# A change to a kernel

A Trainium2 kernel in Tile for eight cores. Each change is traced through the code before it is run; then its result is given, and at the end why.

## The inputs

From the reference program:

~~~python
D_MODEL = 1024
BATCH = 1
SEQ = 1024
DEPTH = 1
MEM_LEN = 256
HG_HEADS = 4
HG_DK = 128
HG_DV = 128
HG_WIDTH = HG_HEADS * HG_DV
HG_CHUNK = 64
SG_GROUPS = 4
SG_DIM = 128
SG_WIDTH = SG_GROUPS * SG_DIM
SG_CHUNK = 128
MIX_WIDTH = HG_WIDTH + SG_WIDTH
IN_WIDTH = 4 * HG_WIDTH + 2 * SG_WIDTH
X_HEADS = 4
X_HEAD_DIM = D_MODEL // X_HEADS
D_FF = 2816
ALPHA = (2.0 * DEPTH) ** 0.25
BETA = (8.0 * DEPTH) ** -0.25
LN_EPS = 1e-5
kernel_name = "hybrid_hgrn2_sgu_macaron_deepnorm"
_drawn_inputs = setup_float32
def setup_float32(seed: int = 0) -> dict:
    key = jax.random.key(0)
    ks = iter(jax.random.split(key, 48))
    L = DEPTH
    def nrm(shape, scale):
        return jax.random.normal(next(ks), shape, jnp.float32) * scale
    def gain(shape):
        return 1.0 + nrm(shape, 0.05)
    def bias(shape):
        return nrm(shape, 0.01)
    d_in = D_MODEL ** -0.5
    f_in = D_FF ** -0.5
    return {
        "x": nrm((BATCH, SEQ, D_MODEL), 1.0),
        "mem": nrm((BATCH, MEM_LEN, D_MODEL), 1.0),
        "ffn1_w_gate": nrm((L, D_MODEL, D_FF), d_in),
        "ffn1_w_up": nrm((L, D_MODEL, D_FF), d_in),
        "ffn1_w_down": nrm((L, D_FF, D_MODEL), f_in * BETA),
        "ln1_g": gain((L, D_MODEL)),
        "ln1_b": bias((L, D_MODEL)),
        "w_in": nrm((L, D_MODEL, IN_WIDTH), d_in),
        "hg_lb_logits": nrm((DEPTH + 1, HG_HEADS, HG_DK), 0.5),
        "hg_norm_g": gain((L, HG_DV)),
        "sg_ln_g": gain((L, SG_GROUPS, SG_DIM)),
        "sg_ln_b": bias((L, SG_GROUPS, SG_DIM)),
        "sg_w_s": nrm((L, SG_GROUPS, SG_CHUNK, SG_CHUNK), SG_CHUNK ** -0.5),
        "sg_b_s": gain((L, SG_GROUPS, SG_CHUNK)),
        "w_out": nrm((L, MIX_WIDTH, D_MODEL), (MIX_WIDTH ** -0.5) * BETA),
        "ln2_g": gain((L, D_MODEL)),
        "ln2_b": bias((L, D_MODEL)),
        "mem_ln_g": gain((L, D_MODEL)),
        "mem_ln_b": bias((L, D_MODEL)),
        "xa_w_q": nrm((L, D_MODEL, D_MODEL), d_in),
        "xa_w_k": nrm((L, D_MODEL, D_MODEL), d_in),
        "xa_w_v": nrm((L, D_MODEL, D_MODEL), d_in * BETA),
        "xa_w_o": nrm((L, D_MODEL, D_MODEL), d_in * BETA),
        "ln3_g": gain((L, D_MODEL)),
        "ln3_b": bias((L, D_MODEL)),
        "ffn2_w_gate": nrm((L, D_MODEL, D_FF), d_in),
        "ffn2_w_up": nrm((L, D_MODEL, D_FF), d_in),
        "ffn2_w_down": nrm((L, D_FF, D_MODEL), f_in * BETA),
        "ln4_g": gain((L, D_MODEL)),
        "ln4_b": bias((L, D_MODEL)),
    }
def setup_float32(seed=0):
    import zlib
    import numpy as np
    out = dict(_drawn_inputs(seed))
    spreads = {}
    factors = {'ln1_b': 4.805,
     'hg_norm_g': 5.016,
     'sg_ln_g': 7.085,
     'sg_ln_b': 30.206,
     'sg_b_s': 5.238,
     'ln2_b': 5.637,
     'mem_ln_g': 8.0,
     'mem_ln_b': 41.0,
     'ln3_b': 5.657,
     'ln4_b': 5.86}
    for name, (base, spread) in spreads.items():
        noise = np.random.default_rng([zlib.crc32(name.encode()), seed]).standard_normal(out[name].shape)
        drawn = base * np.exp(spread * noise) if base else spread * noise
        out[name] = __import__('jax').numpy.asarray(drawn.astype(out[name].dtype))
    for name, factor in factors.items():
        out[name] = (out[name] * factor).astype(out[name].dtype)
    return out
def setup_inputs():
    return {k: jnp.asarray(v).astype(jnp.bfloat16) for k, v in setup_float32(0).items()}
~~~

## The kernel

This version passes the check below. Parts that the changes do not touch are left out, as marked.

~~~python
import numpy as np
from concourse import bass, mybir
from concourse.libnrt import PhysicalAddress, get_dma_mask_from_physical, logical_to_physical_core_id
F32 = mybir.dt.float32
BF16 = mybir.dt.bfloat16
U16 = mybir.dt.uint16
AF = mybir.ActivationFunctionType
OP = mybir.AluOpType
AX = mybir.AxisListType
P = 128
KB = 8
KORD = (4, 5, 6, 0, 7, 1, 2, 3)
D = 1024
ALPHA = 2.0 ** 0.25
EPS = 1e-5
EPS_R = EPS / (ALPHA * ALPHA)
BIG = 1e34
def input_shard_spec():
    tok2 = ("core_a", "core_b")
    all8 = ("core_a", "core_b", "hbm")
    return {
        "x": (None, tok2, None),
        "ffn1_w_gate": (None, None, "hbm"),
        "ffn1_w_up": (None, None, "hbm"),
        "ffn1_w_down": (None, "hbm", None),
        "ffn2_w_gate": (None, None, "hbm"),
        "ffn2_w_up": (None, None, "hbm"),
        "ffn2_w_down": (None, "hbm", None),
        "xa_w_k": (None, None, all8),
        "xa_w_v": (None, None, all8),
    }
def kernel(tc, ins, outs):
    nc = tc.nc
    V, A, T, G, S = nc.vector, nc.scalar, nc.tensor, nc.gpsimd, nc.sync
    out = outs[0]
    before = np.zeros((8 * P, 8), np.float32)
# ... lines 37 to 40 left out
    with ExitStack() as st:
        cst = st.enter_context(tc.tile_pool(name="cst", bufs=1))
        wp = st.enter_context(tc.tile_pool(name="wp", bufs=10))
        act = st.enter_context(tc.tile_pool(name="act", bufs=1))
        rot = st.enter_context(tc.tile_pool(name="rot", bufs=2))
        pmm = st.enter_context(tc.tile_pool(name="pmm", bufs=4, space=bass.MemoryType.PSUM))
        py = st.enter_context(tc.tile_pool(name="py", bufs=1, space=bass.MemoryType.PSUM))
        ptr = st.enter_context(tc.tile_pool(name="ptr", bufs=2, space=bass.MemoryType.PSUM))
        def mm_bank(shape, dt=F32):
            return pmm.tile(shape, dt, tag="mm", name="mm")
        def tr_bank(shape):
            return ptr.tile(shape, BF16, tag="tr", name="tr")
        def ybank():
            return [py.tile([P, 512], F32, tag=f"y{h}", name=f"y{h}") for h in range(2)]
        COLS = ((0, 512), (512, 896), (896, 1024))
        def ypieces(y, z):
            return [y[0][:], y[1][:, 0:384], z[:, 0:P]]
        fz = cst.tile([P, 512], BF16, name="fz")
        V.memset(fz[:], 0.0)
        def fill(n):
            ps = mm_bank([P, 512])
            for i in range(n):
                m = T.matmul(ps[:], lhsT=fz[:, 0:P], rhs=fz[:], start=True, stop=True)
                if i == 0:
                    tc.keep_in_program_order(m)
        part_mine = act.tile([P, D], BF16, name="part_mine")
        part_recv = act.tile([P, D], BF16, name="part_recv")
        kv_mine = act.tile([P, 512], BF16, name="kv_mine")
        kv_all = act.tile([P, 8, 512], BF16, name="kv_all")
        be_mine = act.tile([P, 4], F32, name="be_mine")
        be_all = act.tile([P, 8, 4], F32, name="be_all")
        st_mine = act.tile([P, 2, 256], BF16, name="st_mine")
        st_all = [act.tile([P, 8, 256], BF16, name=f"st_all{i}") for i in range(2)]
        o_mine = act.tile([P, D], BF16, name="o_mine")
        o_all = act.tile([P, 7, D], BF16, name="o_all")
        cc = st.enter_context(tc.collective(
            replica_groups=[list(range(8))],
            shared_outs=[part_recv[:], kv_all[:], be_all[:], st_all[0][:], st_all[1][:], o_all[:]], sems=15))
        s_part, s_kv, s_be, s_st0, s_st1, s_h3, s_part2, *s_o = cc.sems
        region = [None]
        def order(*engines):
            if region[0] is not None:
                region[0].__exit__(None, None, None)
            region[0] = tc.manual_schedule(engines=set(engines)) if engines else None
            if engines:
                region[0].__enter__()
        PE, ACT, DVE, POOL = (mybir.EngineType.PE, mybir.EngineType.Activation, mybir.EngineType.DVE,
                              mybir.EngineType.Pool)
        order(PE)
        xin = [act.tile([P, D], BF16, tag="tmp", bufs=8, name="xin") for _ in range(2)]
        for b in range(2):
            S.dma_start(out=xin[b][:], in_=ins["x"][0, b * P:(b + 1) * P, :])
        pid_a = A.partition_id()
        pid_v = V.partition_id()
        issued, depth = [], 3
        def load(out, in_):
            d = S.dma_start(out=out, in_=in_)
            if len(issued) >= depth:
                tc.add_manual_dep(d.ins, issued[-depth].ins.name, mybir.DependencyInfo(
                    mybir.DependencyClass.Sync, mybir.DependencyReason.DATA), reason="pace")
            issued.append(d)
        def wtile():
            return wp.tile([P, 4096], BF16, tag="w", name="w")
        wg, wu, wd = ins["ffn1_w_gate"], ins["ffn1_w_up"], ins["ffn1_w_down"]
        f1_gu = []
        for p in range(6):
# ... lines 107 to 114 left out
            if p == 1:
                memt = act.tile([P, 2, D], BF16, tag="m6", name="memt")
                load(out=memt[:], in_=ins["mem"][0].rearrange("(b p) d -> p b d", p=P))
        def load_rows(w, r0, nb):
            t = wtile()
            tv = t[:].rearrange("p (b n) -> p b n", b=4)
            for b0 in range(0, nb, 2):
                b1 = min(b0 + 2, nb)
                load(out=tv[:, b0:b1, :],
                     in_=w[r0 + b0 * P:r0 + b1 * P, :].rearrange("(b p) n -> p b n", p=P))
            return tv
        def load_cols(w, c0, n):
            t = wtile()
            tv = t[:].rearrange("p (k n) -> p k n", k=KB)
            for k0 in (0, 4):
                load(out=tv[:, k0:k0 + 4, 0:n],
                     in_=w[k0 * P:(k0 + 4) * P, c0:c0 + n].rearrange("(k p) n -> p k n", p=P))
            return tv
# ... lines 133 to 135 left out
        for j, nm in enumerate(("xa_w_k", "xa_w_v")):
            load(out=wkvv[:, j], in_=ins[nm][0].rearrange("(k p) n -> p k n", p=P))
        sgw = act.tile([P, 4, P], BF16, name="sgw")
        load(out=sgw[:], in_=ins["sg_w_s"][0].rearrange("g t s -> t g s"))
        w_in = ins["w_in"][0]
        w_f = load_cols(w_in, 512, 512)
        w_iv = load_cols(w_in, 1024, 512)
# ... lines 143 to 146 left out
        w_g = load_cols(w_in, 1536, 512)
        w_o = [load_rows(ins["w_out"][0], b * 512, 4) for b in range(2)]
        w_xq = [load_cols(ins["xa_w_q"][0], b * 512, 512) for b in range(2)]
        depth = 3
        w_xo = [load_rows(ins["xa_w_o"][0], b * 512, 4) for b in range(2)]
        f2 = []
        for i in range(3):
            nb = 4 if i < 2 else 3
            f2.append((load_cols(ins["ffn2_w_gate"][0], i * 512, nb * P),
                       load_cols(ins["ffn2_w_up"][0], i * 512, nb * P)))
        f2_d = [load_rows(ins["ffn2_w_down"][0], b * P, min(4, 11 - b)) for b in (0, 4, 8)]
        ident = cst.tile([P, P], BF16, name="ident")
        G.memset(ident[:], 0.0)
        G.affine_select(out=ident[:], in_=ident[:], compare_op=OP.not_equal, fill=1.0, base=0,
                        pattern=[[-1, P]], channel_multiplier=1)
        tri = cst.tile([P, P], BF16, name="tri")
        G.memset(tri[:], 1.0)
        G.affine_select(out=tri[:], in_=tri[:], compare_op=OP.is_ge, fill=0.0, base=0,
                        pattern=[[1, P]], channel_multiplier=-1)
        ones = cst.tile([P, P], BF16, name="ones")
        G.memset(ones[:], 1.0)
        epsr = cst.tile([P, 2], F32, name="epsr")
        G.memset(epsr[:], EPS_R)
        mhalf = cst.tile([P, 4], F32, name="mhalf")
        G.memset(mhalf[:], -0.5)
        segc = cst.tile([P, 4, 8], F32, name="segc")
        G.memset(segc[:], 1.0)
        G.memset(segc[:, :, 0:1], 0.0)
        segm = cst.tile([P, 4, P], BF16, name="segm")
        G.memset(segm[:], 1.0)
        G.memset(segm[:, :, 0:1], 0.0)
        rows = cst.tile([P, P], BF16, name="rows")
        G.memset(rows[:], 0.0)
        names = [("ln1_g", 8), ("ln1_b", 8), ("ln2_g", 8), ("ln2_b", 8), ("ln3_g", 8), ("ln3_b", 8),
                 ("mem_ln_g", 8), ("mem_ln_b", 8), ("hg_lb_logits", 8), ("sg_ln_g", 4), ("sg_ln_b", 4), ("hg_norm_g", 1)]
        col = {}
        r = 0
        for nm, n in names:
            ap = ins[nm]
            if nm == "hg_lb_logits":
                src = ap.rearrange("a h d -> (a h) d")
            elif nm in ("sg_ln_g", "sg_ln_b"):
                src = ap[0]
            elif nm == "hg_norm_g":
                src = ap[0:1, :]
            else:
                src = ap[0].rearrange("(k p) -> k p", p=P)
            G.dma_start(out=rows[r:r + n, :], in_=src)
            col[nm] = r
            r += n
        bsb = act.tile([P, 4, P], BF16, name="bsb")
        G.dma_start(out=bsb[:].rearrange("p g c -> p (g c)"),
                    in_=ins["sg_b_s"][0].rearrange("g c -> (g c)").unsqueeze(0).to_broadcast([P, 512]))
        ln4r = cst.tile([1, 2, D], BF16, name="ln4r")
        G.dma_start(out=ln4r[:, 0, :], in_=ins["ln4_g"][0:1, :])
        G.dma_start(out=ln4r[:, 1, :], in_=ins["ln4_b"][0:1, :])
        ln4 = cst.tile([P, 2, D], BF16, name="ln4")
        pid_g = G.partition_id()
        bef = cst.tile([P, 8], F32, name="bef")
        G.dma_start(out=bef[:], in_=before_t[bass.ds(pid_g * P, P), :])
        xT = act.tile([P, KB, 256], BF16, tag="x4", name="xT")
        off_a = (pid_a % 2, 1 - pid_a % 2)
        off_v = (pid_v % 2, 1 - pid_v % 2)
        fill(6)
        for b in range(2):
            for hf in range(2):
                tp = tr_bank([P, 4, P])
                for k in range(4):
                    T.transpose(tp[:, k, :], xin[b][:, (hf * 4 + k) * P:(hf * 4 + k + 1) * P], ident[:])
                if hf == 0:
                    V.tensor_copy(out=xT[:, 0:4, bass.ds(off_v[1 - b] * P, P)], in_=tp[:])
                else:
                    A.copy(out=xT[:, 4:8, bass.ds(off_a[1 - b] * P, P)], in_=tp[:])
            fill(2)
        def ln_stats(y, eps, between=None):
            stt = rot.tile([P, 3, 6], F32, tag="bst", name="bst")
            for i, t in enumerate(y):
                V.bn_stats(out=stt[:, i, :], in_=t)
            mv = rot.tile([P, 2], F32, tag="mv", name="mv")
            V.bn_aggr(out=mv[:], in_=stt[:, 0:len(y), :].rearrange("p a b -> p (a b)"))
            rs = rot.tile([P, 2], F32, tag="rs", name="rs")
            V.tensor_scalar(out=mv[:, 1:2], in0=mv[:, 1:2], scalar1=eps, scalar2=None, op0=OP.add)
            G.tensor_tensor(out=rs[:, 0:1], in0=mv[:, 1:2], in1=mhalf[:, 0:1], op=OP.pow)
            if between is not None:
                between()
            V.tensor_scalar(out=rs[:, 1:2], in0=mv[:, 0:1], scalar1=rs[:, 0:1], scalar2=-1.0,
                            op0=OP.mult, op1=OP.mult)
            return mv, rs
        def ln_norm(y, mv, rs):
            n = rot.tile([P, D], BF16, tag="nrm", bufs=3, name="nrm")
            c = 512
            for t in y[1:]:
                w = t.shape[-1]
                V.tensor_scalar(out=n[:, c:c + w], in0=t, scalar1=mv[:, 0:1], scalar2=rs[:, 0:1],
                                op0=OP.subtract, op1=OP.mult)
                c += w
            A.activation(out=n[:, 0:512], in_=y[0], func=AF.Identity, scale=rs[:, 0:1], bias=rs[:, 1:2])
            return n
        def ln_out(n, gn, bn, dst, c0=0, dve=True):
            for hf in (1, 0):
                tp = tr_bank([P, 4, P])
# ... lines 248 to 258 left out
        def ln_T(y, eps, gn, bn, dst, which):
            n = ln_norm(y, *ln_stats(y, eps))
            fill(6)
            bc = []
            for hf in range(2):
                ps = mm_bank([P, 512])
                m = T.matmul(ps[:], lhsT=ones[0:1, :], rhs=ln4r[:, which, hf * 512:hf * 512 + 512], start=True, stop=True)
                tc.keep_in_program_order(m)
                bc.append(ps)
            ln_out(n, gn, bn, dst)
            for hf in range(2):
                A.copy(out=ln4[:, which, hf * 512:hf * 512 + 512], in_=bc[hf][:])
        hT = act.tile([P, 11, 256], BF16, tag="h7", name="hT")
        h1T = act.tile([P, KB, P], BF16, tag="hres", bufs=2, name="h1T")
        mT = act.tile([P, KB, 256], BF16, name="mT")
        mem_n = []
        for p in range(6):
            if p == 2:
                order(PE, ACT, DVE)
                prm = cst.tile([P, P], F32, name="prm")
                tp = tr_bank([P, 4, P])
                T.transpose(tp[:, 0, :], rows[:], ident[:])
                V.tensor_copy(out=prm[:], in_=tp[:, 0, :])
                def pc(nm, i):
                    return prm[:, col[nm] + i:col[nm] + i + 1]
            if p in (2, 3):
                my = [memt[:, p - 2, 0:512], memt[:, p - 2, 512:1024]]
                mem_n.append(ln_norm(my, *ln_stats(my, EPS)))
            if p in (3, 4):
                ln_out(mem_n[p - 3], "mem_ln_g", "mem_ln_b", mT, (p - 3) * P)
            nb = 2 if p < 5 else 1
            gp = mm_bank([P, 2, 256])
            up = mm_bank([P, 2, 256])
            for dst, j in ((gp, 0), (up, 1)):
                for b in range(nb):
                    for k in range(KB):
                        T.matmul(dst[:, b, :], lhsT=f1_gu[p][:, j, k, b * P:(b + 1) * P], rhs=xT[:, k, :],
                                 start=(k == 0), stop=(k == KB - 1))
            sg = rot.tile([P, 2, 256], F32, tag="sg", name="sg")
            A.activation(out=sg[:, 0:nb], in_=gp[:, 0:nb], func=AF.Silu)
            V.scalar_tensor_tensor(out=hT[:, 2 * p:2 * p + nb, :], in0=sg[:, 0:nb], scalar=0.5 / ALPHA,
                                   in1=up[:, 0:nb], op0=OP.mult, op1=OP.mult)
        kt = act.tile([P, 4, 4, P], BF16, tag="m6", name="kt")
        sc = act.tile([P, 4, P], BF16, name="sc")
        G.memset(kt[:], 0.0)
        G.memset(sc[:], 0.0)
        lb = cst.tile([P, 3, 4], F32, name="lb")
        lo = col["hg_lb_logits"]
        V.tensor_tensor(out=lb[:, 1, :], in0=prm[:, lo + 4:lo + 8], in1=prm[:, lo:lo + 4], op=OP.subtract)
        A.activation(out=lb[:, 2, :], in_=lb[:, 1, :], func=AF.Exp)
        V.tensor_scalar(out=lb[:, 2, :], in0=lb[:, 2, :], scalar1=1.0, scalar2=None, op0=OP.add)
        V.reciprocal(out=lb[:, 0, :], in_=lb[:, 2, :])
        V.tensor_scalar(out=lb[:, 1, :], in0=lb[:, 0, :], scalar1=-1.0, scalar2=1.0, op0=OP.mult, op1=OP.add)
        V.tensor_scalar(out=lb[:, 2, :], in0=lb[:, 1, :], scalar1=-1.0, scalar2=None, op0=OP.mult)
        sgl = act.tile([P, 4], F32, name="sgl")
        V.tensor_scalar(out=sgl[:], in0=prm[:, col["sg_ln_g"]:col["sg_ln_g"] + 4], scalar1=1.0 / ALPHA, scalar2=None,
                        op0=OP.mult)
        def ffn1_down(dst, hf, c0, first, last):
            for b in range(11):
                T.matmul(dst[:], lhsT=hT[:, b, c0:c0 + P], rhs=f1_d[b // 4][:, b % 4, hf * 512:hf * 512 + 512],
                         start=(first and b == 0), stop=(last and b == 10), skip_group_check=True)
        for hf in range(2):
            yp = mm_bank([P, 512])
            ffn1_down(yp, hf, 0, True, True)
            if hf == 0:
                A.copy(out=part_mine[:, 0:512], in_=yp[:])
            else:
                V.tensor_copy(out=part_mine[:, 512:1024], in_=yp[:])
        def to_partner(dst, src, sem):
            for arm in tc.SwitchCoreId([POOL], n=128):
                me = arm.pa.phys
                pa = PhysicalAddress.from_phys(me ^ 1)
                cc.remote_dma(dst, src, remote_sem=sem, pid=pa.pnc, routing_id=pa.rid,
                              dma_engine_mask=get_dma_mask_from_physical(me, me ^ 1))
            cc.wait_inc(sem, 16, acquire=[dst])
        to_partner(part_recv[:], part_mine[:], s_part)
        def residual(dst, c0, c1, src, t0):
            for kk in range(c0 // P, c1 // P):
                T.matmul(dst[:, kk * P - c0:(kk + 1) * P - c0], lhsT=src[:, kk, t0:t0 + P], rhs=ident[:],
                         start=(kk == c0 // P), stop=False, skip_group_check=True)
        def own(dst, c0, c1):
            for b in range(11):
                T.matmul(dst, lhsT=hT[:, b, P:2 * P], rhs=f1_d[b // 4][:, b % 4, c0:c1],
                         start=False, stop=False, skip_group_check=True)
        def add_part(dst, c0, c1):
            T.matmul(dst, lhsT=ident[:], rhs=part_recv[:, c0:c1], start=False, stop=True, skip_group_check=True)
        z = mm_bank([P, 512])
        y = ypieces(ybank(), z)
        for i in range(3):
# ... lines 348 to 354 left out
        wT = act.tile([P, 4, P], BF16, name="wT")
        tp = tr_bank([P, 4, P])
        for g in range(4):
            T.transpose(tp[:, g, :], sgw[:, g, :], ident[:])
        mv1, rs1 = ln_stats(y, EPS_R, lambda: V.tensor_tensor(
            out=wT[:], in0=tp[:], in1=tri[:].unsqueeze(1).to_broadcast([P, 4, P]), op=OP.mult))
# ... lines 361 to 369 left out
        A.copy(out=kv_mine[:], in_=kvp[:])
        def proj_T_h(ps, w, src, heads):
            for h in heads:
                for k in KORD:
                    T.matmul(ps[:, h, :], lhsT=w[:, k, h * P:(h + 1) * P], rhs=src[:, k, :],
                             start=(k == KORD[0]), stop=(k == KORD[-1]))
        def proj_T(w, src):
            ps = mm_bank([P, 4, P])
            proj_T_h(ps, w, src, range(4))
            return ps
        def proj_arriving(blocks, src):
            yb = ybank()
            started = set()
            for k in KORD:
                for first, dst, w in blocks:
                    T.matmul(dst, lhsT=w(k), rhs=src[:, k, :], start=(first and k == KORD[0]), stop=(k == KORD[-1]),
                             skip_group_check=True)
                for i, (c0, c1) in enumerate(COLS[0:2]):
                    if c0 <= k * P < c1:
                        T.matmul(yb[i][:, k * P - c0:(k + 1) * P - c0], lhsT=src[:, k, :], rhs=ident[:],
                                 start=(i not in started), stop=False, skip_group_check=True)
                        started.add(i)
            return yb
        def out_part(dst, c0, c1, w, src, kks, last):
            for kk in kks:
                T.matmul(dst, lhsT=src[:, kk, :], rhs=w[kk // 4][:, kk % 4, c0:c1],
                         start=False, stop=(last and kk == kks[-1]), skip_group_check=True)
        def out_last(yb, w, src, kks, done):
            z = mm_bank([P, 512])
            y = ypieces(yb, z)
            for i in range(2):
                out_part(y[i], *COLS[i], w, src, kks, True)
            residual(y[2], *COLS[2], done, 0)
            out_part(y[2], *COLS[2], w, src, range(KB), True)
            return y
        def proj_tok(w, src):
            ps = mm_bank([P, 512])
            for k in range(KB):
                T.matmul(ps[:], lhsT=src[:, k, :], rhs=w[:, k, :], start=(k == 0), stop=(k == KB - 1))
            return ps
        order(PE, ACT, DVE, POOL)
        sig = act.tile([P, 4, P], F32, tag="tmp", bufs=8, name="sig")
        lf = act.tile([P, 4, P], F32, tag="tmp", bufs=8, name="lf")
        kk_ = act.tile([P, 4, P], F32, name="kk_")
        bcs = act.tile([P, 4, P], F32, name="bcs")
        iv = act.tile([P, 512], BF16, name="iv")
        dke = act.tile([P, 4, P], F32, tag="tmp", bufs=8, name="dke")
        kdT = act.tile([P, 4, P], BF16, name="kdT")
        bm_ = act.tile([P, 4, 4, 32], F32, tag="tmp", bufs=8, name="bm_")
        es = [act.tile([P, 4, P], F32, tag="ke", bufs=4, name="ke") for _ in range(4)]
        eb = act.tile([P, 4, P], F32, tag="tmp", bufs=8, name="eb")
        qh = act.tile([P, 4, P], BF16, name="qh")
        qt = act.tile([P, 4, P], BF16, name="qt")
        kd = act.tile([P, 4, P], BF16, name="kd")
        vg = act.tile([P, 4, P], F32, tag="tmp", bufs=8, name="vg")
        uT = act.tile([P, 4, P], F32, tag="tmp", bufs=8, name="uT")
        rp = mm_bank([P, 4, P])
        T.matmul(rp[:].rearrange("p g t -> p (g t)"), lhsT=ones[:], rhs=wT[:].rearrange("p g t -> p (g t)"),
                 start=True, stop=True)
        fp = mm_bank([P, 4, P])
        yb = proj_arriving([(h == 0, fp[:, h, :], lambda k, h=h: w_f[:, k, h * P:(h + 1) * P]) for h in range(4)], h1T)
        sgb = act.tile([P, 4, P], F32, name="sgb")
        for g in range(4):
            V.scalar_tensor_tensor(out=sgb[:, g, :], in0=rp[:, g, :], scalar=pc("sg_ln_b", g), in1=bsb[:, g, :],
                                   op0=OP.mult, op1=OP.add)
        ivp = proj_tok(w_iv, h1T)
        qp = proj_T(w_q, h1T)
        A.activation(out=sig[:], in_=fp[:], func=AF.Tanh, scale=0.5)
        V.tensor_scalar(out=sig[:], in0=sig[:], scalar1=0.5, scalar2=0.5, op0=OP.mult, op1=OP.add)
        for hh in range(2):
            hs = slice(2 * hh, 2 * hh + 2)
            for h in (2 * hh, 2 * hh + 1):
                V.tensor_scalar(out=lf[:, h, :], in0=sig[:, h, :], scalar1=lb[:, 1, h:h + 1], scalar2=lb[:, 0, h:h + 1],
                                op0=OP.mult, op1=OP.add)
            A.activation(out=lf[:, hs, :], in_=lf[:, hs, :], func=AF.Ln)
        for hh in range(2):
            hs = slice(2 * hh, 2 * hh + 2)
            V.tensor_tensor_scan(out=bcs[:, hs, :].rearrange("p h t -> p (h t)"),
                                 data0=segm[:, hs, :].rearrange("p h t -> p (h t)"),
                                 data1=lf[:, hs, :].rearrange("p h t -> p (h t)"), initial=0.0, op0=OP.mult, op1=OP.add)
        for h in range(4):
            G.tensor_scalar(out=kk_[:, h, :], in0=sig[:, h, :], scalar1=lb[:, 2, h:h + 1], scalar2=lb[:, 1, h:h + 1],
                            op0=OP.mult, op1=OP.add)
        V.tensor_copy(out=be_mine[:], in_=bcs[:, :, P - 1])
        inc = cc.remote_dma_broadcast_einops(be_all[:], be_mine[:], remote_sem=s_be, repeat="R p f -> S p R f")
# ... lines 455 to 457 left out
        def ke_sub(E, i):
            n = 32 * (i + 1)
            E.tensor_tensor(out=es[i][:, :, 0:n], in0=bcs[:, :, 0:n], in1=mid[:, :, i:i + 1].to_broadcast([P, 4, n]),
                            op=OP.subtract)
        def ke_exp(i):
            n = 32 * (i + 1)
            A.activation(out=es[i][:, :, 0:n], in_=es[i][:, :, 0:n], func=AF.Exp, scale=-1.0)
        def ke_mul(i):
            n = 32 * (i + 1)
            V.scalar_tensor_tensor(out=kt[:, i, :, 0:n], in0=es[i][:, :, 0:n], scalar=BIG, in1=kk_[:, :, 0:n],
                                   op0=OP.min, op1=OP.mult)
        ke_sub(V, 3)
        ke_sub(V, 2)
        G.tensor_tensor(out=bm_[:], in0=b4, in1=mid.unsqueeze(3).to_broadcast([P, 4, 4, 32]), op=OP.subtract)
        ke_sub(G, 1)
        ke_sub(G, 0)
        for hh in range(2):
            hs = slice(2 * hh, 2 * hh + 2)
            for h in (2 * hh, 2 * hh + 1):
                A.activation(out=dke[:, h, :], in_=bcs[:, h, :], func=AF.Exp, scale=-1.0, bias=bcs[:, h, P - 1:P])
            V.tensor_tensor(out=kdT[:, hs, :], in0=dke[:, hs, :], in1=kk_[:, hs, :], op=OP.mult)
        A.copy(out=iv[:], in_=ivp[:])
        vp = mm_bank([P, 512])
        for k0 in (0, 4):
# ... lines 482 to 485 left out
            for h in (k0 // 2, k0 // 2 + 1):
                T.transpose(tp[:, h % 2, :], kdT[:, h, :], ident[:])
            V.tensor_copy(out=kd[:, hs, :], in_=tp[:])
        uu = mm_bank([P, 4, P])
        proj_T_h(uu, w_u, h1T, (0,))
        upp = mm_bank([P, 4, P])
        for h in range(4):
            T.matmul(upp[:, h, :], lhsT=kd[:, h, :], rhs=iv[:, h * P:(h + 1) * P], start=True, stop=True)
        A.activation(out=bm_[:], in_=bm_[:], func=AF.Exp)
        A.activation(out=eb[:], in_=bcs[:], func=AF.Exp)
        for i, sem in enumerate((s_st0, s_st1)):
            A.copy(out=st_mine[:, i, :], in_=upp[:, 2 * i:2 * i + 2, :].rearrange("p h d -> p (h d)"))
            inc = cc.remote_dma_broadcast_einops(st_all[i][:], st_mine[:, i, :], remote_sem=sem, repeat="R p f -> S p R f")
# ... lines 499 to 501 left out
        proj_T_h(uu, w_u, h1T, (1,))
        gp = proj_tok(w_g, h1T)
        for i in (3, 2, 1, 0):
            ke_exp(i)
        V.scalar_tensor_tensor(out=qt[:], in0=bm_[:].rearrange("p h i t -> p h (i t)"), scalar=BIG, in1=qp[:],
                               op0=OP.min, op1=OP.mult)
        bmk = act.tile([P, 4, 8], F32, name="bmk")
        pre = act.tile([P, 4, 8], F32, name="pre")
        wgt = act.tile([P, 4, 8], F32, name="wgt")
        V.tensor_tensor(out=bmk[:], in0=be_all[:].rearrange("p c h -> p h c"),
                        in1=bef[:].unsqueeze(1).to_broadcast([P, 4, 8]), op=OP.mult)
        V.tensor_tensor_scan(out=pre[:].rearrange("p h c -> p (h c)"), data0=segc[:].rearrange("p h c -> p (h c)"),
                             data1=bmk[:].rearrange("p h c -> p (h c)"), initial=0.0, op0=OP.mult, op1=OP.add)
        V.tensor_tensor(out=pre[:], in0=pre[:, :, 7:8].to_broadcast([P, 4, 8]), in1=pre[:], op=OP.subtract)
        A.activation(out=wgt[:], in_=pre[:], func=AF.Exp)
        V.tensor_tensor(out=qh[:], in0=eb[:], in1=qp[:], op=OP.mult)
        for i in (3, 2, 1, 0):
            ke_mul(i)
        V.tensor_tensor(out=wgt[:], in0=wgt[:], in1=bef[:].unsqueeze(1).to_broadcast([P, 4, 8]), op=OP.mult)
        scp = mm_bank([P, 4, P])
        for h in range(4):
            for i in range(4):
                T.matmul(scp[:, h, 32 * i:32 * i + 32], lhsT=kt[:, i, h, :], rhs=qt[:, h, 32 * i:32 * i + 32],
                         start=True, stop=True)
        proj_T_h(uu, w_u, h1T, (2, 3))
        gt = act.tile([P, 512], F32, tag="tmp", bufs=8, name="gt")
        gs_ = act.tile([P, 4, P], F32, tag="tmp", bufs=8, name="gs_")
        ub = act.tile([P, 4, P], F32, tag="tmp", bufs=8, name="ub")
        ug = act.tile([P, 4, P], F32, tag="tmp", bufs=8, name="ug")
        sq = act.tile([P, 4, P], F32, tag="tmp", bufs=8, name="sq")
        vst = act.tile([P, 4, 6], F32, name="vst")
        vmv = act.tile([P, 4, 2], F32, name="vmv")
        vrs = act.tile([P, 4], F32, name="vrs")
        vn = act.tile([P, 4, P], BF16, name="vn")
        us = act.tile([P, 7, 4, P], BF16, tag="h7", name="us")
        ss = act.tile([P, 4], F32, name="ss")
        rr = act.tile([P, 4], F32, name="rr")
        oa = act.tile([P, 4, P], BF16, name="oa")
        mixT = act.tile([P, 8, P], BF16, name="mixT")
        A.activation(out=vg[:], in_=vp[:].rearrange("p (g c) -> p g c", g=4), func=AF.Gelu_apprx_tanh)
        A.activation(out=gt[:], in_=gp[:], func=AF.Tanh, scale=0.5)
        A.activation(out=uT[:], in_=uu[:], func=AF.Gelu_apprx_tanh)
        V.copy_predicated(out=sc[:], mask=tri[:].bitcast(U16).unsqueeze(1).to_broadcast([P, 4, P]), data=scp[:])
        for g in range(4):
            V.bn_stats(out=vst[:, g, :], in_=vg[:, g, :])
        for g in range(4):
            V.bn_aggr(out=vmv[:, g, :], in_=vst[:, g, :])
        V.tensor_scalar(out=vrs[:], in0=vmv[:, :, 1], scalar1=EPS, scalar2=None, op0=OP.add)
        G.tensor_tensor(out=vrs[:], in0=vrs[:], in1=mhalf[:], op=OP.pow)
        ops = [mm_bank([P, 2, P]) for _ in range(2)]
        for h in range(4):
            T.matmul(ops[h // 2][:, h % 2, :], lhsT=sc[:, h, :], rhs=iv[:, h * P:(h + 1) * P], start=(h % 2 == 0),
                     stop=False, skip_group_check=True)
        def scaled_states(pr_, engines):
            for n, e in enumerate(engines):
                c, h = n // 2, 2 * pr_ + n % 2
                src, w = st_all[pr_][:, c, (n % 2) * P:(n % 2 + 1) * P], wgt[:, h, c:c + 1]
                if e == "A":
                    A.activation(out=us[:, c, h, :], in_=src, func=AF.Copy, scale=w)
                else:
                    (G if e == "G" else V).tensor_scalar(out=us[:, c, h, :], in0=src, scalar1=w, scalar2=None, op0=OP.mult)
        def add_states(pr_):
            for c in range(7):
                for h in (2 * pr_, 2 * pr_ + 1):
                    T.matmul(ops[pr_][:, h % 2, :], lhsT=qh[:, h, :], rhs=us[:, c, h, :], start=False, stop=(c == 6),
                             skip_group_check=True)
        def squares(pr_):
            for h in (2 * pr_, 2 * pr_ + 1):
                A.activation(out=sq[:, h, :], in_=ops[pr_][:, h % 2, :], func=AF.Square, accum_out=ss[:, h:h + 1])
        def rms(pr_):
            hs = slice(2 * pr_, 2 * pr_ + 2)
            V.tensor_scalar(out=rr[:, hs], in0=ss[:, hs], scalar1=1.0 / P, scalar2=EPS, op0=OP.mult, op1=OP.add)
            G.tensor_tensor(out=rr[:, hs], in0=rr[:, hs], in1=mhalf[:, hs], op=OP.pow)
        def gate(pr_):
            for h in (2 * pr_, 2 * pr_ + 1):
                V.scalar_tensor_tensor(out=oa[:, h, :], in0=ops[pr_][:, h % 2, :], scalar=rr[:, h:h + 1],
                                       in1=gs_[:, h, :], op0=OP.mult, op1=OP.mult)
        def to_mix(pr_):
            tp = tr_bank([P, 2, P])
            for h in (2 * pr_, 2 * pr_ + 1):
                T.transpose(tp[:, h % 2, :], oa[:, h, :], ident[:])
            V.tensor_scalar(out=mixT[:, 2 * pr_:2 * pr_ + 2, :], in0=tp[:], scalar1=pc("hg_norm_g", 0),
                            scalar2=0.5 / ALPHA, op0=OP.mult, op1=OP.mult)
        fill(4)
        scaled_states(0, "VAVVAVAVVAVAVA")
        add_states(0)
        fill(2)
        for g in range(4):
            G.tensor_scalar(out=vn[:, g, :], in0=vg[:, g, :], scalar1=vmv[:, g, 0:1], scalar2=vrs[:, g:g + 1],
                            op0=OP.subtract, op1=OP.mult)
        G.tensor_tensor(out=ub[:], in0=uT[:], in1=sgb[:], op=OP.mult)
        for g in range(4):
            A.activation(out=ug[:, g, :], in_=uT[:, g, :], func=AF.Copy, scale=sgl[:, g:g + 1])
        scaled_states(1, "VVAVVVAVVVAVVA")
        V.scalar_tensor_tensor(out=gs_[:].rearrange("p h d -> p (h d)"), in0=gt[:], scalar=1.0, in1=gp[:],
                               op0=OP.add, op1=OP.mult)
        add_states(1)
        sp = mm_bank([P, 4, P])
        for g in range(4):
            T.matmul(sp[:, g, :], lhsT=vn[:, g, :], rhs=wT[:, g, :], start=True, stop=True)
        squares(0)
        squares(1)
        rms(0)
        V.tensor_tensor(out=ug[:], in0=sp[:], in1=ug[:], op=OP.mult)
        rms(1)
        V.scalar_tensor_tensor(out=mixT[:, 4:8, :], in0=ub[:], scalar=1.0 / ALPHA, in1=ug[:], op0=OP.mult, op1=OP.add)
        fill(3)
        A.activation(out=epsr[:, 1:2], in_=epsr[:, 0:1], func=AF.Exp)
        y0, y1 = yb[0][:], yb[1][:, 0:384]
        gate(0)
        out_part(y0, *COLS[0], w_o, mixT, (4, 5, 6, 7), False)
        to_mix(0)
        gate(1)
        out_part(y1, *COLS[1], w_o, mixT, (4, 5, 6, 7), False)
        to_mix(1)
        out_part(y0, *COLS[0], w_o, mixT, (0, 1), False)
        out_part(y1, *COLS[1], w_o, mixT, (0, 1), False)
        y = out_last(yb, w_o, mixT, (2, 3), h1T)
        h2T = act.tile([P, KB, P], BF16, tag="hres", bufs=2, name="h2T")
        ln_T(y, EPS_R, "ln2_g", "ln2_b", h2T, 0)
        order(PE, ACT, DVE)
        qT = act.tile([P, 8, P], BF16, tag="tmp", bufs=8, name="qT")
        mx = act.tile([P, 4], F32, name="mx")
        sm = act.tile([P, 4], F32, name="sm")
        pr = act.tile([P, 4, 256], BF16, tag="tmp", bufs=8, name="pr")
        pn = act.tile([P, 4, 256], BF16, tag="tmp", bufs=8, name="pn")
        pT = act.tile([P, 4, 2, P], BF16, tag="tmp", bufs=8, name="pT")
        oT = act.tile([P, 8, P], BF16, tag="tmp", bufs=8, name="oT")
        def q_head(h):
            ps = mm_bank([P, 2, P])
            for e in range(2):
                j = 2 * (h % 2) + e
                for k in KORD:
                    T.matmul(ps[:, e, :], lhsT=w_xq[h // 2][:, k, j * P:(j + 1) * P], rhs=h2T[:, k, :],
                             start=(k == KORD[0]), stop=(k == KORD[-1]))
            A.activation(out=qT[:, 2 * h:2 * h + 2, :], in_=ps[:], func=AF.Copy, scale=1.0 / 16)
        def score(h):
            ps = mm_bank([P, 256])
            for e in range(2):
                T.matmul(ps[:], lhsT=qT[:, 2 * h + e, :], rhs=kv_all[:, 2 * h + e, 0:256], start=(e == 0), stop=(e == 1))
            V.tensor_reduce(out=mx[:, h:h + 1], in_=ps[:], axis=AX.X, op=OP.max, negate=True)
            return ps
        def soft(h, ps):
            A.activation(out=pr[:, h, :], in_=ps[:], func=AF.Exp, bias=mx[:, h:h + 1], accum_out=sm[:, h:h + 1])
        def norm(h):
            V.reciprocal(out=sm[:, h:h + 1], in_=sm[:, h:h + 1])
            V.tensor_scalar(out=pn[:, h, :], in0=pr[:, h, :], scalar1=sm[:, h:h + 1], scalar2=1.0 / ALPHA,
                            op0=OP.mult, op1=OP.mult)
        def p_trans(h):
            tp = tr_bank([P, 2, P])
            for mb in range(2):
                T.transpose(tp[:, mb, :], pn[:, h, mb * P:(mb + 1) * P], ident[:])
            V.tensor_copy(out=pT[:, h], in_=tp[:])
        def pv(h):
            ps = mm_bank([P, 2, P])
            for e in range(2):
                for mb in range(2):
                    T.matmul(ps[:, e, :], lhsT=kv_all[:, 2 * h + e, 256 + mb * P:256 + (mb + 1) * P],
                             rhs=pT[:, h, mb, :], start=(mb == 0), stop=(mb == 1))
            A.copy(out=oT[:, 2 * h:2 * h + 2, :], in_=ps[:])
# ... lines 662 to 691 left out
        h3T = act.tile([P, KB, P], BF16, tag="hres", bufs=2, name="h3T")
# ... lines 693 to 696 left out
        h2f = act.tile([P, 11, 256], BF16, tag="h7", name="h2f")
        def gate_up(i, src, c0):
# ... lines 699 to 709 left out
            sg = rot.tile([P, 4, P], F32, tag="sg", name="sg")
# ... lines 711 to 714 left out
        def down(dst, c0, c1, t0, first):
            for b in range(11):
                T.matmul(dst, lhsT=h2f[:, b, t0:t0 + P], rhs=f2_d[b // 4][:, b % 4, c0:c1],
                         start=(first and b == 0), stop=(first and b == 10), skip_group_check=True)
# ... lines 719 to 730 left out
        A.activation(out=epsr[:, 1:2], in_=epsr[:, 0:1], func=AF.Sqrt)
# ... lines 732 to 739 left out
        stt = rot.tile([P, 3, 6], F32, tag="bst", name="bst")
        for i in range(3):
            V.bn_stats(out=stt[:, i, :], in_=y[i])
        mv = rot.tile([P, 2], F32, tag="mv", name="mv")
        V.bn_aggr(out=mv[:], in_=stt[:].rearrange("p a b -> p (a b)"))
        rs = rot.tile([P, 2], F32, tag="rs", name="rs")
        A.activation(out=rs[:, 0:1], in_=mv[:, 1:2], func=AF.Sqrt, bias=epsr[:, 0:1])
        of = act.tile([P, D], F32, tag="x4", name="of")
        def centre(c0, c1):
            for i, (p0, p1) in enumerate(COLS):
                a, b = max(c0, p0), min(c1, p1)
                if a < b:
                    V.scalar_tensor_tensor(out=of[:, a:b], in0=y[i][:, a - p0:b - p0], scalar=mv[:, 0:1],
                                           in1=ln4[:, 0, a:b], op0=OP.subtract, op1=OP.mult)
        def scale(c0, c1):
            V.scalar_tensor_tensor(out=o_mine[:, c0:c1], in0=of[:, c0:c1], scalar=rs[:, 1:2], in1=ln4[:, 1, c0:c1],
                                   op0=OP.mult, op1=OP.add)
        centre(0, 256)
        V.reciprocal(out=rs[:, 1:2], in_=rs[:, 0:1])
# ... lines 759 to 768 left out
            def phys(r):
                return logical_to_physical_core_id(arm.logical - rank + r, arm.node_id_4)
# ... lines 771 to 791 left out
~~~

## The check

Each version is built for the chip and then run in the instruction-level simulator with its race detector on. The run must end, and the outputs must be finite and agree with the reference within bounds. A version can fail by a data race, a semaphore race, a deadlock, NaN or inf, wrong values, a read of memory that it has not written, or a refusal by the build. The simulator fills memory that was never written with NaN and refuses most reads of bytes that still belong to an earlier tile. Tile gives a tile its slot at its first write; tiles of one tag take their slots in the order in which the code first writes them, while other ready work may be reordered; a deadlock over slots is found when the kernel is built.

## Change 1, to the kernel above

~~~diff
--- before.py
+++ after.py
@@ -61,6 +61,12 @@
             ps = mm_bank([P, 512])
             for i in range(n):
                 m = T.matmul(ps[:], lhsT=fz[:, 0:P], rhs=fz[:], start=True, stop=True)
+                if i == 0:
+                    tc.keep_in_program_order(m)
+        def fill_tr(n):
+            tp = tr_bank([P, 4, P])
+            for i in range(n):
+                m = T.transpose(tp[:, i % 4, :], fz[:, 0:P], ident[:])
                 if i == 0:
                     tc.keep_in_program_order(m)
         part_mine = act.tile([P, D], BF16, name="part_mine")
@@ -178,15 +184,13 @@
         rows = cst.tile([P, P], BF16, name="rows")
         G.memset(rows[:], 0.0)
         names = [("ln1_g", 8), ("ln1_b", 8), ("ln2_g", 8), ("ln2_b", 8), ("ln3_g", 8), ("ln3_b", 8),
-                 ("mem_ln_g", 8), ("mem_ln_b", 8), ("hg_lb_logits", 8), ("sg_ln_g", 4), ("sg_ln_b", 4), ("hg_norm_g", 1)]
+                 ("mem_ln_g", 8), ("mem_ln_b", 8), ("hg_lb_logits", 8), ("hg_norm_g", 1)]
         col = {}
         r = 0
         for nm, n in names:
             ap = ins[nm]
             if nm == "hg_lb_logits":
                 src = ap.rearrange("a h d -> (a h) d")
-            elif nm in ("sg_ln_g", "sg_ln_b"):
-                src = ap[0]
             elif nm == "hg_norm_g":
                 src = ap[0:1, :]
             else:
@@ -194,9 +198,11 @@
             G.dma_start(out=rows[r:r + n, :], in_=src)
             col[nm] = r
             r += n
-        bsb = act.tile([P, 4, P], BF16, name="bsb")
-        G.dma_start(out=bsb[:].rearrange("p g c -> p (g c)"),
-                    in_=ins["sg_b_s"][0].rearrange("g c -> (g c)").unsqueeze(0).to_broadcast([P, 512]))
+        sgr = act.tile([P, 2, 512], BF16, name="sgr")
+        for i, nm in enumerate(("sg_ln_g", "sg_ln_b")):
+            G.dma_start(out=sgr[:, i, :], in_=ins[nm][0].rearrange("g c -> (g c)").unsqueeze(0).to_broadcast([P, 512]))
+        bsr = act.tile([1, 512], BF16, name="bsr")
+        G.dma_start(out=bsr[:], in_=ins["sg_b_s"][0].rearrange("g c -> (g c)").unsqueeze(0))
         ln4r = cst.tile([1, 2, D], BF16, name="ln4r")
         G.dma_start(out=ln4r[:, 0, :], in_=ins["ln4_g"][0:1, :])
         G.dma_start(out=ln4r[:, 1, :], in_=ins["ln4_b"][0:1, :])
@@ -310,9 +316,6 @@
         V.reciprocal(out=lb[:, 0, :], in_=lb[:, 2, :])
         V.tensor_scalar(out=lb[:, 1, :], in0=lb[:, 0, :], scalar1=-1.0, scalar2=1.0, op0=OP.mult, op1=OP.add)
         V.tensor_scalar(out=lb[:, 2, :], in0=lb[:, 1, :], scalar1=-1.0, scalar2=None, op0=OP.mult)
-        sgl = act.tile([P, 4], F32, name="sgl")
-        V.tensor_scalar(out=sgl[:], in0=prm[:, col["sg_ln_g"]:col["sg_ln_g"] + 4], scalar1=1.0 / ALPHA, scalar2=None,
-                        op0=OP.mult)
         def ffn1_down(dst, hf, c0, first, last):
             for b in range(11):
                 T.matmul(dst[:], lhsT=hT[:, b, c0:c0 + P], rhs=f1_d[b // 4][:, b % 4, hf * 512:hf * 512 + 512],
@@ -423,15 +426,8 @@
         kd = act.tile([P, 4, P], BF16, name="kd")
         vg = act.tile([P, 4, P], F32, tag="tmp", bufs=8, name="vg")
         uT = act.tile([P, 4, P], F32, tag="tmp", bufs=8, name="uT")
-        rp = mm_bank([P, 4, P])
-        T.matmul(rp[:].rearrange("p g t -> p (g t)"), lhsT=ones[:], rhs=wT[:].rearrange("p g t -> p (g t)"),
-                 start=True, stop=True)
         fp = mm_bank([P, 4, P])
         yb = proj_arriving([(h == 0, fp[:, h, :], lambda k, h=h: w_f[:, k, h * P:(h + 1) * P]) for h in range(4)], h1T)
-        sgb = act.tile([P, 4, P], F32, name="sgb")
-        for g in range(4):
-            V.scalar_tensor_tensor(out=sgb[:, g, :], in0=rp[:, g, :], scalar=pc("sg_ln_b", g), in1=bsb[:, g, :],
-                                   op0=OP.mult, op1=OP.add)
         ivp = proj_tok(w_iv, h1T)
         qp = proj_T(w_q, h1T)
         A.activation(out=sig[:], in_=fp[:], func=AF.Tanh, scale=0.5)
@@ -526,13 +522,12 @@
         proj_T_h(uu, w_u, h1T, (2, 3))
         gt = act.tile([P, 512], F32, tag="tmp", bufs=8, name="gt")
         gs_ = act.tile([P, 4, P], F32, tag="tmp", bufs=8, name="gs_")
-        ub = act.tile([P, 4, P], F32, tag="tmp", bufs=8, name="ub")
-        ug = act.tile([P, 4, P], F32, tag="tmp", bufs=8, name="ug")
         sq = act.tile([P, 4, P], F32, tag="tmp", bufs=8, name="sq")
         vst = act.tile([P, 4, 6], F32, name="vst")
         vmv = act.tile([P, 4, 2], F32, name="vmv")
         vrs = act.tile([P, 4], F32, name="vrs")
         vn = act.tile([P, 4, P], BF16, name="vn")
+        wTs = sgw
         us = act.tile([P, 7, 4, P], BF16, tag="h7", name="us")
         ss = act.tile([P, 4], F32, name="ss")
         rr = act.tile([P, 4], F32, name="rr")
@@ -582,30 +577,33 @@
                 T.transpose(tp[:, h % 2, :], oa[:, h, :], ident[:])
             V.tensor_scalar(out=mixT[:, 2 * pr_:2 * pr_ + 2, :], in0=tp[:], scalar1=pc("hg_norm_g", 0),
                             scalar2=0.5 / ALPHA, op0=OP.mult, op1=OP.mult)
-        fill(4)
+        sp = mm_bank([P, 4, P])
+        T.matmul(sp[:].rearrange("p g t -> p (g t)"), lhsT=ones[0:1, :], rhs=bsr[:], start=True, stop=False,
+                 skip_group_check=True)
+        for g in range(4):
+            T.matmul(sp[:, g, :], lhsT=sgr[:, 1, g * P:(g + 1) * P], rhs=wT[:, g, :], start=False, stop=False,
+                     skip_group_check=True)
+        fill_tr(8)
         scaled_states(0, "VAVVAVAVVAVAVA")
         add_states(0)
-        fill(2)
         for g in range(4):
-            G.tensor_scalar(out=vn[:, g, :], in0=vg[:, g, :], scalar1=vmv[:, g, 0:1], scalar2=vrs[:, g:g + 1],
-                            op0=OP.subtract, op1=OP.mult)
-        G.tensor_tensor(out=ub[:], in0=uT[:], in1=sgb[:], op=OP.mult)
+            V.tensor_scalar(out=wTs[:, g, :], in0=wT[:, g, :], scalar1=vrs[:, g:g + 1], scalar2=None, op0=OP.mult)
         for g in range(4):
-            A.activation(out=ug[:, g, :], in_=uT[:, g, :], func=AF.Copy, scale=sgl[:, g:g + 1])
-        scaled_states(1, "VVAVVVAVVVAVVA")
-        V.scalar_tensor_tensor(out=gs_[:].rearrange("p h d -> p (h d)"), in0=gt[:], scalar=1.0, in1=gp[:],
-                               op0=OP.add, op1=OP.mult)
+            V.scalar_tensor_tensor(out=vn[:, g, :], in0=vg[:, g, :], scalar=vmv[:, g, 0:1],
+                                   in1=sgr[:, 0, g * P:(g + 1) * P], op0=OP.subtract, op1=OP.mult)
+        fill_tr(8)
+        for g in range(4):
+            T.matmul(sp[:, g, :], lhsT=vn[:, g, :], rhs=wTs[:, g, :], start=False, stop=True, skip_group_check=True)
+        scaled_states(1, "AVAGAVAAVGAVAV")
         add_states(1)
-        sp = mm_bank([P, 4, P])
-        for g in range(4):
-            T.matmul(sp[:, g, :], lhsT=vn[:, g, :], rhs=wT[:, g, :], start=True, stop=True)
         squares(0)
         squares(1)
         rms(0)
-        V.tensor_tensor(out=ug[:], in0=sp[:], in1=ug[:], op=OP.mult)
+        V.scalar_tensor_tensor(out=mixT[:, 4:8, :], in0=sp[:], scalar=1.0 / ALPHA, in1=uT[:], op0=OP.mult, op1=OP.mult)
+        V.scalar_tensor_tensor(out=gs_[:].rearrange("p h d -> p (h d)"), in0=gt[:], scalar=1.0, in1=gp[:],
+                               op0=OP.add, op1=OP.mult)
         rms(1)
-        V.scalar_tensor_tensor(out=mixT[:, 4:8, :], in0=ub[:], scalar=1.0 / ALPHA, in1=ug[:], op0=OP.mult, op1=OP.add)
-        fill(3)
+        fill_tr(4)
         A.activation(out=epsr[:, 1:2], in_=epsr[:, 0:1], func=AF.Exp)
         y0, y1 = yb[0][:], yb[1][:, 0:384]
         gate(0)
~~~

### Trace

1. The hunks in order.
   - `fill` keeps its body, and `fill_tr(n)` is added: one `tr` tile, n transposes of `fz`.
   - `names` loses `sg_ln_g` and `sg_ln_b`, and the matching `src` branch goes.
   - `bsb` goes. `sgr [P,2,512]` and `bsr [1,512]`, both BF16 in `act`, arrive with three Pool DMAs.
   - `sgl` goes.
   - `rp`, its matmul and `sgb` go, which is one `mm` tile fewer.
   - `ub` and `ug` (tag `tmp`) go, and `wTs = sgw` appears.
   - `sp` moves up, seeded by `bsr` and `sgr[:,1]`. `wTs` and `vn` are computed on DVE. The engine string of `scaled_states(1, ...)` changes. `mixT[:,4:8]` becomes one DVE op, and `gs_` is written after it. `fill` calls become `fill_tr`.

2. Removed names. Does anything still use them? `sgl` was read by the `ug` activation, `sgb` by `ub`, `bsb` and `rp` by `sgb`; all of these are deleted. `pc("sg_ln_b", g)` and `prm[:, col["sg_ln_g"]...]` are deleted too. The remaining `col` keys are nine groups of 8 plus 1, so r ends at 73 and fits 128 rows of `rows`. `hg_norm_g` sits at row 72, found through `col`. Nothing printed dangles.

3. New loads. `sgr[:, i, :]` is [P,512], and the source is (4,128) flattened and broadcast to [P,512]. `bsr[:]` is [1,512] from an unsqueezed [1,512]. Source and destination are both BF16, so there is no cast. Row 0 of `bsr` and all 128 partitions of `sgr` are written before their first PE or DVE read, and Tile orders those through tile accesses. Per partition, 2048+1024 bytes come in, while 1024 (`bsb`), 2048 (`sgb`) and `sgl` go. Space does not grow.

4. Arithmetic of `sp`, with c on partitions and t on the free axis.
   - The seed has `lhsT=ones[0:1, :]` (K=1, M=128) and `rhs=bsr[:]` (N=512), giving b_s[g,t] on every c. 512 fp32 columns are exactly one bank.
   - Next, `lhsT=sgr[:, 1, g*P:(g+1)*P]` holds ln_b[g,c] on every s, with `rhs=wT[:, g, :]`, giving ln_b[c]·Σ_s wT[s,t]. That is the old `rp*sg_ln_b`.
   - Last, `vn` = (vg−mean)·ln_g[c], and `wTs` = wT[s,t]·vrs[s]. Both `vg` and `vrs` carry the token s on partitions, since `vg` comes from `vp` in token layout. The product sums ln_g[c]·(vg−mean)·vrs·wT over s, the old `vn`·`wT` scaled by `sgl` without its 1/ALPHA.
   - `mixT[:,4:8]` = sp/ALPHA·uT, which equals the old `ub/ALPHA + sp*ug`. The formula agrees.

5. Rounding. `wT` is already bf16, and `wTs` adds one bf16 rounding of it. `vn` is rounded once, as before, at a larger scale. `sgr` and `bsr` hold the bf16 inputs exactly. The rounding of `mixT` is unchanged. Two sums that were fp32 on DVE are now fp32 in PSUM. No cancellation of large terms is added that the old final addition lacked.

6. Accumulation flags of `sp`. The Trainium skill's PSUM page says that a first matmul clears the bits of the whole bank on its quadrants, and that later matmuls without that flag add where the bit is set. The seed has `start=True` and writes all 512 columns on 128 partitions, so every bit is set. The four matmuls on `sgr` and the four on `vn` have `start=False`, so each adds. No second start falls on that bank, because `ops` and the `tr` tiles live in other banks. The only reader is the DVE op on `mixT`, after the fourth `vn` matmul.

7. `mm` slots (4). First writes run fp, ivp, qp, vp, uu, upp, gp, scp, ops0, ops1, sp.
   - fp, ivp, qp and vp fill four slots. uu takes fp's after the Tanh, upp takes ivp's after `A.copy(out=iv[:]...)`, and gp takes upp's after both `st_mine` copies.
   - scp takes qp's after `qh`. ops0 and ops1 take vp's and uu's after `vg` and `uT`, or scp's after the predicated copy into `sc`.
   - sp takes the third of those, with gp, ops0, ops1 and sp now live.
   
   Could sp hold the fourth slot too long? Between sp and the `z` in `out_last`, no other `mm` tile is requested, because the three fills moved to `tr`. `z` takes a slot after the `mixT` op frees sp or `gs_` frees gp, and both precede it on DVE. The late `gs_` keeps gp live longer, yet nothing waits for gp in between. No cycle.

8. `tr` slots (2). Each `fill_tr` tile is touched by PE alone, so its release waits only on PE. The preceding `tr` tiles in `kd` are drained by `V.tensor_copy`, early on DVE. `to_mix` takes its tile after the third fill. Output and input of the transpose are both BF16, and `i % 4` stays inside [P,4,P], 1024 bytes in a bank. `ident` is bound before the first call.

9. `tmp` slots (8). First writes are now sig, lf, bm_, dke, eb, vg, gt, uT, then sq, then gs_. The first eight fill the pool beyond the freed `xin`. sq is first written at `squares(0)`, by when `sig` (last read by `kk_`) or another early tile is done. gs_ comes next on DVE, when `lf`, `bm_`, `dke` and `eb` have had their last reads at `bcs`, `qt`, `kdT` and `qh`. The swap of sq and gs_ matches the new code order, so sq does not wait on gs_.

10. Engine order, as a cycle test.
    - DVE: first states, `wTs`, `vn`, second states, `rms(0)`, `mixT`, `gs_`, `rms(1)`.
    - PE: seed, fill, `add_states(0)`, fill, `vn` matmuls, `add_states(1)`.
    - ACT: its shares of both state sets, then `squares`.
    - Pool: the `vrs` power, two state scalings, the `rr` powers.
    
    The `vn` matmuls need `wTs` and `vn`, which need only `vrs` and `vg`. `squares` needs both `add_states`. `rms` follows. `mixT` needs sp, already issued before `add_states(1)`. Every edge points forward.

11. The string `AVAGAVAAVGAVAV` has 14 letters, so n runs 0 to 13: n=0 is c=0,h=2; n=3 is c=1,h=3 on Pool; n=9 is c=4,h=3 on Pool; n=13 is c=6,h=3. All 14 blocks that `add_states(1)` reads get written. Pool reads SBUF `st_all[1]` and `wgt` and writes `us`, touching no PSUM. Does Pool's new read of received bytes go unordered against arrival? The wait on `s_st1` lies in lines left out (499 to 501); the DVE and ACT readers of that same tile rest on it equally through tile tracking, and `to_partner` shows the form `cc.wait_inc(sem, 16, acquire=[dst])`. Nothing printed singles Pool out.

12. Alias `wTs = sgw`. Is `sgw` still needed? Its readers are the four transposes that build `wT`, long before, on PE. The DVE write is a tracked write after read on one tile, and `wT` itself depends on those transposes. The shape [P,4,P] BF16 fits. The later read by the `vn` matmuls names that same tile. The seed-phase matmuls read `wT`, which is not overwritten.

13. Operand legality. `vn` takes fp32 `vg`, an fp32 [P,1] scalar and bf16 `sgr`, all in SBUF from partition 0. The `mixT` op has one PSUM input (`sp`) and SBUF `uT`, within the PSUM page's limit of one PSUM tensor input per VectorE instruction. `gs_` has one as well (`gp`). `gate(0)` reads `gs_` and `rr` after both are written.

14. Weighing. No fault was met in slots, order, flags, shapes or formula. The riskiest new access is the accumulation onto `sp` across interleaved work, closed by the single `start=True` seed over all 512 columns; next is Pool's read of `st_all[1]`, whose wait is unseen. The forecast is that this version should pass.

Verdict before the run: it passes the check (chance of passing: 88 in 100).

### Result

The version passed the check.

## Why change 1 passed

A near version deadlocked:

~~~text
concourse.bass_interp.DeadlockException: Deadlock detected!
Tile mm_1160 (needed by I-1161, InstMatmult from kernel.py::63) is waiting for a slot of tag 'mm' (without tag= or offset=, a tile's tag is its name) of pool 'pmm' (bufs=4); all of that tag's slots are held by mm_1062, mm_1148, mm_1149, mm_1154.
Tile w_226 (needed by I-227, InstDMACopy from kernel.py::97) is waiting for a slot of tag 'w' (without tag= or offset=, a tile's tag is its name) of pool 'wp' (bufs=10); all of that tag's slots are held by w_196, w_199, w_202, w_205, w_208, w_211, w_214, w_217, w_220, w_223.
[cut]
~~~

From that version to this one:

~~~diff
--- before.py
+++ after.py
@@ -62,4 +62,10 @@
             for i in range(n):
                 m = T.matmul(ps[:], lhsT=fz[:, 0:P], rhs=fz[:], start=True, stop=True)
+                if i == 0:
+                    tc.keep_in_program_order(m)
+        def fill_tr(n):
+            tp = tr_bank([P, 4, P])
+            for i in range(n):
+                m = T.transpose(tp[:, i % 4, :], fz[:, 0:P], ident[:])
                 if i == 0:
                     tc.keep_in_program_order(m)
@@ -578,5 +584,5 @@
             T.matmul(sp[:, g, :], lhsT=sgr[:, 1, g * P:(g + 1) * P], rhs=wT[:, g, :], start=False, stop=False,
                      skip_group_check=True)
-        fill(2)
+        fill_tr(8)
         scaled_states(0, "VAVVAVAVVAVAVA")
         add_states(0)
@@ -586,5 +592,5 @@
             V.scalar_tensor_tensor(out=vn[:, g, :], in0=vg[:, g, :], scalar=vmv[:, g, 0:1],
                                    in1=sgr[:, 0, g * P:(g + 1) * P], op0=OP.subtract, op1=OP.mult)
-        fill(2)
+        fill_tr(8)
         for g in range(4):
             T.matmul(sp[:, g, :], lhsT=vn[:, g, :], rhs=wTs[:, g, :], start=False, stop=True, skip_group_check=True)
@@ -598,5 +604,5 @@
                                op0=OP.add, op1=OP.mult)
         rms(1)
-        fill(2)
+        fill_tr(4)
         A.activation(out=epsr[:, 1:2], in_=epsr[:, 0:1], func=AF.Exp)
         y0, y1 = yb[0][:], yb[1][:, 0:384]
~~~

The tightest place is tag `mm` with `bufs=4`. Once `sp = mm_bank([P, 4, P])` moves ahead of the states, `gp`, the two `ops` tiles and `sp` are all live together. None can be freed early:
- `sp` is read by the DVE write of `mixT[:, 4:8, :]`, after the `vn` matmuls.
- `gp` is last read by the `gs_` op, which follows that write on DVE.
- `ops` waits for `add_states` and then `gate`.

Under `order(PE, ACT, DVE, POOL)`, PE reaches the filler matmuls first. In the near version `fill(2)` there asks for a fifth `mm` tile, and everything that would free a slot stands behind it.

The message shows this: `mm_1160` waits while `mm_1062`, `mm_1148`, `mm_1149` and `mm_1154` hold all four slots. These are likely `gp`, the two `ops` and `sp`. Five seed matmuls fit between 1154 and 1160, so the waiting tile is likely that first `fill(2)`. The `w_226` wait is likely a consequence.

`fill_tr(8)` takes its tile from `tr_bank`, where only PE touches it, so no `mm` slot is requested before `z`. The second `fill(2)`, ahead of the `vn` matmuls, would likely block too (not run). In the earlier passing kernel `sp` came after the first two fills, so only three slots were held there.

That a tag's slots are finite and held comes from the code and the message; that a slot is freed only after its tile's last access is how Tile releases a tile.

The trace in hindsight. The forecast was right. Step 7 decided it: it counted "gp, ops0, ops1 and sp now live" and saw that no `mm` tile is requested before `z` because the fills moved to `tr`. Step 8 closed the `tr` side, and step 10 the engine order. One sentence of step 10 is too narrow: it says that `wTs` and `vn` need only `vrs` and `vg`, but those ops also read `wT`, `vmv` and `sgr`. All three are written by earlier code, so its conclusion stands. Step 14 ranked the accumulation onto `sp` as the riskiest access, although the near version shows that the slot count was the tighter place. Step 11 rested on left-out lines for the `s_st1` wait. The pass settles the simulator's view of Pool's read of `st_all[1]` and of the `sgw` reuse; it says nothing of a chip.

To carry over. When a change makes a PSUM tile live earlier, count the live tiles of its tag at every later request, fillers included, and where they hold all `bufs` slots, check that at least one tile's last access does not stand behind that request, either on an ordered engine or through anything it waits for.
